# A change to a kernel

A Trainium2 kernel in Tile for eight cores. Each change is traced through the code before it is run; then its result is given, and at the end why.

## The inputs

From the reference program:

~~~python
D_MODEL = 1024
BATCH = 1
SEQ = 4096
DEPTH = 1
N_META = 16
N_Q_HEADS = 8
N_KV_HEADS = 2
HEAD_DIM = 64
Q_GROUP = N_Q_HEADS // N_KV_HEADS
ATTN_DIM = N_Q_HEADS * HEAD_DIM
KV_DIM = N_KV_HEADS * HEAD_DIM
WINDOW = 128
BLK = 128
PAD = BLK - N_META
N_BUCKETS = 32
MAX_DISTANCE = 128
CONV_CH = D_MODEL // 2
CONV_W = 3
IN_PROJ = ATTN_DIM + 2 * KV_DIM + 3 * CONV_CH
MIX_DIM = ATTN_DIM + CONV_CH
SPLITS = (ATTN_DIM, ATTN_DIM + KV_DIM, ATTN_DIM + 2 * KV_DIM,
          ATTN_DIM + 2 * KV_DIM + CONV_CH, ATTN_DIM + 2 * KV_DIM + 2 * CONV_CH)
N_GROUPS = 4
EXPERTS_PER_GROUP = 8
N_EXPERTS = N_GROUPS * EXPERTS_PER_GROUP
TOP_K = 2
D_EXPERT = D_MODEL // 2
MOE_BLK = 128
EPS = 1e-6
NEG_INF = -1e30
kernel_name = 'hymba_swa_sink_shortconv_hier_moe'
_drawn_inputs = setup_float32
def setup_float32(seed: int = 0) -> dict:
    key = jax.random.key(0)
    ks = jax.random.split(key, 20)
    f32 = jnp.float32
    def nrm(k, shape, scale):
        return jax.random.normal(k, shape, f32) * scale
    def gain(k, shape):
        return 1.0 + 0.02 * jax.random.normal(k, shape, f32)
    return {
        'x': nrm(ks[0], (BATCH, SEQ, D_MODEL), 1.0),
        'meta_tokens': nrm(ks[1], (N_META, D_MODEL), 1.0),
        'rel_bias': nrm(ks[2], (N_BUCKETS, N_Q_HEADS), 0.2),
        'mix_norm_g': gain(ks[3], (DEPTH, D_MODEL)),
        'w_in': nrm(ks[4], (DEPTH, D_MODEL, IN_PROJ), D_MODEL ** -0.5),
        'q_norm_g': gain(ks[5], (DEPTH, HEAD_DIM)),
        'k_norm_g': gain(ks[6], (DEPTH, HEAD_DIM)),
        'attn_sinks': nrm(ks[7], (DEPTH, N_Q_HEADS), 0.5),
        'conv_w': nrm(ks[8], (DEPTH, CONV_W, CONV_CH), CONV_W ** -0.5),
        'attn_out_norm_g': gain(ks[9], (DEPTH, ATTN_DIM)),
        'conv_out_norm_g': gain(ks[10], (DEPTH, CONV_CH)),
        'w_out': nrm(ks[11], (DEPTH, MIX_DIM, D_MODEL), MIX_DIM ** -0.5),
        'ffn_norm_g': gain(ks[12], (DEPTH, D_MODEL)),
        'w_group_router': nrm(ks[13], (DEPTH, D_MODEL, N_GROUPS), D_MODEL ** -0.5),
        'b_group_router': nrm(ks[14], (DEPTH, N_GROUPS), 0.01),
        'w_expert_router': nrm(ks[15], (DEPTH, D_MODEL, N_GROUPS, EXPERTS_PER_GROUP), D_MODEL ** -0.5),
        'b_expert_router': nrm(ks[16], (DEPTH, N_GROUPS, EXPERTS_PER_GROUP), 0.01),
        'w_gate': nrm(ks[17], (DEPTH, N_EXPERTS, D_MODEL, D_EXPERT), D_MODEL ** -0.5),
        'w_up': nrm(ks[18], (DEPTH, N_EXPERTS, D_MODEL, D_EXPERT), D_MODEL ** -0.5),
        'w_down': nrm(ks[19], (DEPTH, N_EXPERTS, D_EXPERT, D_MODEL), D_EXPERT ** -0.5),
    }
def setup_float32(seed=0):
    import zlib
    import numpy as np
    out = dict(_drawn_inputs(seed))
    spreads = {}
    factors = {'q_norm_g': 2.948,
     'k_norm_g': 2.941,
     'attn_sinks': 64.0,
     'attn_out_norm_g': 11.251,
     'conv_out_norm_g': 10.965,
     'b_group_router': 25.205,
     'b_expert_router': 21.337,
     'ffn_norm_g': 6.099}
    for name, (base, spread) in spreads.items():
        noise = np.random.default_rng([zlib.crc32(name.encode()), seed]).standard_normal(out[name].shape)
        drawn = base * np.exp(spread * noise) if base else spread * noise
        out[name] = __import__('jax').numpy.asarray(drawn.astype(out[name].dtype))
    for name, factor in factors.items():
        out[name] = (out[name] * factor).astype(out[name].dtype)
    return out
def setup_inputs():
    return {k: jnp.asarray(v).astype(jnp.bfloat16) for k, v in setup_float32(0).items()}
~~~

## The kernel

This version passes the check below. Parts that the changes do not touch are left out, as marked.

~~~python
import math
import ml_dtypes
import numpy as np
import concourse.bass as bass
from concourse import mybir
from concourse.libnrt import PhysicalAddress, get_dma_mask_from_physical, logical_to_physical_core_id
from concourse.kernels.custom_comms.mesh import tile_mesh_allgather_device, tile_mesh_alltoall_device
RG = [list(range(8))]
BF = mybir.dt.bfloat16
F32 = mybir.dt.float32
F16 = mybir.dt.float16
FR = mybir.dt.float32r
I32 = mybir.dt.int32
U32 = mybir.dt.uint32
AF = mybir.ActivationFunctionType
OP = mybir.AluOpType
# ... lines 17 to 22 stand in the diff
    return {}
def _bucket_table():
    n = np.arange(256)
    nf = np.maximum(n, 1).astype(np.float32)
    large = 16 + (np.log(nf / np.float32(16)) / math.log(128 / 16) * 16).astype(np.int32)
# ... lines 28 to 34 left out
def _place(specs, limit):
# ... lines 36 to 41 left out
        lambda n: (-specs[n][2], -specs[n][0]),
    ]
    orders = [sorted(specs, key=key) for key in keys]
# ... lines 45 to 51 stand in the diff
        for n in order:
            size, t0, t1 = specs[n]
            busy = sorted((offs[m], offs[m] + specs[m][0]) for m in offs if not (specs[m][2] < t0 or specs[m][1] > t1))
# ... lines 55 to 65 left out
class Mem:
    def __init__(self, pool, limit, table):
        self.pool, self.table = pool, table
        size = {}
        for n, (shape, dtype, t0, t1, bufs) in table.items():
# ... lines 71 to 74 left out
    def __call__(self, name):
        shape, dtype, t0, t1, bufs = self.table[name]
        off, per = self.offs[name], self.size[name][0] // bufs
        if bufs == 1:
            return self.pool.tile(list(shape), dtype, name=name, offset=off)
        return [self.pool.tile(list(shape), dtype, name=f"{name}_{i}", offset=off + i * per) for i in range(bufs)]
def kernel(tc, ins, outs):
# ... lines 82 to 84 left out
    pid = nc.partition_id()
# ... lines 86 to 88 left out
    bd = np.zeros((128, 128), np.float32)
    bd[:64, :64] = 1 / 64
    bd[64:, 64:] = 1 / 64
# ... lines 92 to 100 stand in the diff
    mrow = np.zeros((2, 512), np.float32)
    mrow[0, 0:112] = -1e30
    mrow[0, 256:368] = -1e30
    cf_d = nc.inline_tensor(cf_np)
# ... lines 105 to 108 left out
    pm_d = nc.inline_tensor(np.tril(np.ones((8, 8), np.float32), -1))
    toep_d = nc.dram_tensor("toep", [8, 384], BF)
# ... lines 111 to 117 stand in the diff
            tc.sbuf_pool(name="big", bufs=1) as bigp, tc.psum_pool(name="ps", bufs=1) as ps:
        table = {
# ... lines 120 to 123 left out
            "wqr": ([128, 8, 512], FR, 0, 1, 1),
            "wkr": ([128, 8, 256], FR, 0, 1, 1),
            "wv": ([128, 8, 128], BF, 0, 1.4, 1),
            "wr_": ([128, 8, 1536], BF, 0, 4, 1),
            "gb": ([128, 1024], BF, 0, 0.5, 1),
            "zt": ([128, 1024], BF, 0, 1.4, 1),
# ... lines 130 to 135 stand in the diff
            "vz": ([128, 5, 2, 192], F16, 0, 4.3, 1),
            "bias": ([128, 8, 256], BF, 0, 4.3, 1),
            "hnr": ([128, 8, 640], FR, 0, 1, 1),
            "hnh": ([128, 8, 640], F16, 0, 4, 1),
            "hn": ([128, 1024], FR, 0, 0.5, 2),
            "qT0": ([128, 4, 256], FR, 0.9, 3, 1),
            "qT1": ([128, 4, 256], FR, 0.9, 4.3, 1),
            "sq": ([128, 512], FR, 0.9, 1, 2),
            "rs": ([128, 512], F32, 0.9, 1, 2),
            "cT0": ([128, 4, 256], FR, 1.5, 3, 1),
            "cT1": ([128, 4, 256], FR, 3.5, 5, 1),
# ... lines 147 to 150 left out
            "wor": ([128, 8, 1024], FR, 0.95, 5, 1),
            "aT0": ([128, 4, 256], FR, 1.5, 3, 1),
            "aT1": ([128, 4, 256], FR, 3.5, 5, 1),
# ... lines 154 to 156 left out
            "ht0": ([128, 2, 1024], F32, 3, 10, 1),
            "ht1": ([128, 2, 1024], F32, 5, 10, 1),
# ... lines 159 to 165 stand in the diff
            "sg": ([128, 2, NX], F32, 5.6, 8, 2),
# ... lines 167 to 177 stand in the diff
            "vwu": ([128, 8, 128], BF, 8.2, 8.2, 1),
            "vwd": ([128, 1024], BF, 8.2, 8.2, 1),
# ... lines 180 to 186 left out
        for el, (tg, tu, td) in enumerate(((1.6, 1.6, 1.6), (1.6, 1.6, 4.1), (4.1, 4.1, 4.6), (4.6, 4.6, 5.6))):
# ... lines 188 to 190 left out
        M = Mem(bigp, 188 * KB, table)
        def big(shape=(128, 1024), dtype=F32, name="big"):
            return ps.tile(list(shape), dtype, name=name, tag="big", bufs=2)
        def mid(shape=(128, 512), dtype=F32, name="mid"):
            return ps.tile(list(shape), dtype, name=name, tag="mid", bufs=2)
        def cvp(shape=(128, 512), dtype=F32, name="cv"):
            return ps.tile(list(shape), dtype, name=name, tag="cv", bufs=2)
        sml = mid
# ... lines 199 to 204 left out
        rb = cst.tile([32, 8], BF, name="rb")
# ... lines 206 to 209 left out
        nc.scalar.dma_start(out=negs[:], in_=neg_d[:])
        pnz = (pid + 7) // 8
# ... lines 212 to 222 stand in the diff
        halo = nc.sync.dma_start(out=xh[:], in_=x32[bass.ds((pid * 4 - pnz).with_bounds(min_val=0, max_val=31), 1)].rearrange("o p d -> p (o d)"))
        nc.sync.dma_start(out=xh[112:128], in_=ins["meta_tokens"][:, :], cond=(pid < 1))
# ... lines 225 to 230 left out
            after(d_, [halo])
        nc.sync.dma_start(out=wkb[:], in_=w_in[:, :, 512:640])
# ... lines 233 to 239 stand in the diff
        nc.sync.dma_start(out=prow[12:16, :], in_=ins["conv_out_norm_g"][0].rearrange("(k p) -> k p", p=128))
        nc.sync.dma_start(out=prow[16:28, :], in_=ins["conv_w"][0].rearrange("w (k p) -> (w k) p", p=128))
        for j in range(2):
            nc.sync.dma_start(out=prow[28:29, j * 64:(j + 1) * 64], in_=ins["q_norm_g"][0:1, :])
            nc.sync.dma_start(out=prow[29:30, j * 64:(j + 1) * 64], in_=ins["k_norm_g"][0:1, :])
# ... lines 245 to 249 left out
        sinkb = cst.tile([128, 8], BF, name="sinkb")
        nc.sync.dma_start(out=sinkb[:], in_=ins["attn_sinks"][0].partition_broadcast(128))
        mr = M("mr")
        nc.sync.dma_start(out=mr[:], in_=mrow_d[:][bass.ds(pnz.with_bounds(min_val=0, max_val=1), 1)])
        pmask = cst.tile([128, 8], F32, name="pmask")
        nc.sync.dma_start(out=pmask[:], in_=pm_d[:][bass.ds(pid, 1)].rearrange("o e -> (o e)").partition_broadcast(128))
        brt = cst.tile([128, 36], BF, name="brt")
        nc.sync.dma_start(out=brt[:, 0:4], in_=ins["b_group_router"][0].partition_broadcast(128))
        nc.sync.dma_start(out=brt[:, 4:36], in_=ins["b_expert_router"][0].rearrange("g e -> (g e)").partition_broadcast(128))
        gfb = cst.tile([128, 1024], BF, name="gfb")
# ... lines 260 to 264 left out
        nc.gpsimd.memset(zt[:], 0.0)
        eps = cst.tile([128, 1], F32, name="eps")
# ... lines 267 to 275 stand in the diff
        nc.gpsimd.memset(vz[:], 0.0)
        bias = M("bias")
# ... lines 278 to 283 left out
        prm = cst.tile([128, 32], F32, name="prm")
        wrr = cst.tile([128, 8, 36], FR, name="wrr")
# ... lines 286 to 288 left out
        nc.vector.tensor_tensor(toe[:], pt_[0:8, 0:384], negs[:], op=OP.add)
        nc.sync.dma_start(out=toep_d[:], in_=toe[:])
        biasd = nc.sync.dma_start(out=bias[:], in_=bass.AP(toep_d, 0, [[1, 128], [384, 8], [1, 256]]))
        ss = cst.tile([128, 5], F32, name="ss")
        for n_, i in enumerate([1, 2, 3, 4, 0]):
            junk = sm.tile([128, 1024], BF, name="junk", bufs=1)
# ... lines 295 to 307 left out
        for b_ in range(2):
# ... lines 309 to 400 left out
        def load_w(el, which=(0, 1, 2), deps=()):
            ei = pid * 4 + el
            for i in which:
                src = ins[("w_gate", "w_up", "w_down")[i]]
# ... lines 405 to 412 left out
        ygs = M("yg")
        minep = [M(f"mine{p}") for p in range(2)]
        cmbs = M("cmb")
        def attention(part):
            aT = aTp[part]
            for bl in range(2):
                b = part * 2 + bl
                bs = slice(bl * 128, (bl + 1) * 128)
                for kv in range(2):
                    S = big([128, 2, 512])
# ... lines 423 to 441 left out
                    nc.vector.tensor_tensor(den[:], den[:], es[:], op=OP.add)
                    nc.vector.reciprocal(den[:], den[:])
                    for h in range(4):
                        nc.vector.tensor_scalar(p_[:, h], p_[:, h], den[:, h:h + 1], None, op0=OP.mult)
                    ptp = mid([128, 2, 2, 2, 128], F16)
# ... lines 447 to 449 left out
                    nc.scalar.copy(pts[:], ptp[:])
                    po = mid([128, 2, 128])
# ... lines 452 to 456 left out
                    nc.vector.tensor_tensor(aT[:, kv * 2:kv * 2 + 2, bs], po[:], prm[:, 8 + kv * 2:10 + kv * 2].unsqueeze(2).to_broadcast([128, 2, 128]), op=OP.mult)
                    nc.scalar.activation(asq[:, kv * 2:kv * 2 + 2, bs], po[:], AF.Square)
# ... lines 459 to 469 stand in the diff
            first = {}
            if part == 1:
                first[0], first[1] = cvp(), cvp()
                for w_, src, o_ in ((1, aT, 0), (0, cT, 4)):
                    for c in range(4):
                        nc.tensor.matmul(first[w_][:], src[:, c, bs], wor[:, o_ + c, hs_], start=c == 0, stop=c == 3)
            for which, sq_ in ((0, csq), (1, asq)):
                pss = mid([128, 2, 2])
                for t in range(2):
                    for c in range(4):
                        nc.tensor.matmul(pss[:, t], sq_[:, c, t * 128:(t + 1) * 128], ones_b[:, 0:2], start=c == 0, stop=c == 3)
                nc.scalar.activation(rn[:, which], pss[:, :, 0], AF.Ln, bias=eps[:], scale=1 / 512.)
                nc.scalar.activation(rn[:, which], rn[:, which], AF.Exp, scale=-0.5)
            for t in range(2):
                bs = slice(t * 128, (t + 1) * 128)
                for hf in range(2):
                    hs_ = slice(hf * 512, (hf + 1) * 512)
                    early = part == 1 and t == 0 and hf == 0
                    ppc = first[0] if early else mid()
# ... lines 489 to 496 left out
            for t in range(2):
# ... lines 498 to 505 left out
                hTr = hTrs[t]
# ... lines 507 to 515 left out
            for t in range(2):
# ... lines 517 to 519 left out
                nc.vector.scalar_tensor_tensor(lg[:, t, 0:4], pl[:, 0:4], r2s[part][t][:], brt[:, 0:4], op0=OP.mult, op1=OP.add)
                nc.vector.scalar_tensor_tensor(lg[:, t, 8:40], pl[:, 4:36], r2s[part][t][:], brt[:, 4:36], op0=OP.mult, op1=OP.add)
            yield
            yield from route(part, lg, hx)
        def make_hx(part, t):
            if part == 0:
                nc.gpsimd.tensor_tensor(hg[:], htp[part][:, t], gfb[:], op=OP.mult)
                nc.scalar.activation(hxp[part][:, t], hg[:], AF.Copy, scale=r2s[part][t][:])
                return
            nc.vector.scalar_tensor_tensor(hxp[part][:, t], htp[part][:, t], r2s[part][t][:], gfb[:], op0=OP.mult, op1=OP.mult)
        def route(part, lg, hx):
# ... lines 531 to 535 left out
            eif = R.tile([128, 2, 2], F32, name=f"eif{part}")
            for t in range(2):
                nc.vector.max(g8[:, t], lg[:, t, 0:8])
# ... lines 539 to 547 stand in the diff
            for t in range(2):
                nc.vector.max_index(ei8[:, t], e8[:, t], em[:, t])
            nc.vector.tensor_copy(eif[:], ei8[:, :, 0:2])
            oh1 = R.tile([128, 2, 2, 32], F32, name=f"oh1{part}")
            io_b = io32.unsqueeze(1).to_broadcast([128, 2, 32])
            for j in range(2):
                nc.vector.tensor_tensor(oh1[:, j], io_b, eif[:, :, j:j + 1].to_broadcast([128, 2, 32]), op=OP.is_equal)
            ohb = R.tile([128, 2, 32], BF, name=f"ohb{part}")
            nc.vector.tensor_tensor(ohb[:], oh1[:, 0], oh1[:, 1], op=OP.add)
            ge = R.tile([128, 2, 4], F32, name=f"ge{part}")
            gs = R.tile([128, 2], F32, name=f"gs{part}")
            nc.vector.tensor_tensor(ge[:], lg[:, :, 0:4], g8[:, :, 0:1].to_broadcast([128, 2, 4]), op=OP.subtract)
            nc.scalar.activation(ge[:], ge[:], AF.Exp)
            nc.vector.tensor_reduce(gs[:], ge[:], axis=AX.X, op=OP.add)
            d21 = R.tile([128, 2], F32, name=f"d21{part}")
            nc.vector.tensor_tensor(d21[:], e8[:, :, 1], e8[:, :, 0], op=OP.subtract)
# ... lines 564 to 566 left out
            nc.vector.scalar_tensor_tensor(t1[:], d21[:], 1.0, gs[:], op0=OP.add, op1=OP.mult)
            nc.vector.reciprocal(gate[:, 0], t1[:])
            nc.vector.tensor_tensor(gate[:, 1], gate[:, 0], d21[:], op=OP.mult)
            gates.append(gate)
            ohbs.append(ohb)
            ohs1.append(oh1)
            if part == 1:
# ... lines 574 to 614 stand in the diff
                for j in range(2):
                    i_ = nc.gpsimd.indirect_dma_start(
                        out=send_d[part][:], out_offset=bass.IndirectOffsetOnAxis(ap=rowi[:, j, t:t + 1], axis=0),
                        in_=hx[:, t], in_offset=None, bounds_check=NS - 1, oob_is_err=False)
# ... lines 619 to 652 stand in the diff
            nc.vector.tensor_tensor(gr[:], gr[:], rb_[:, 0, :].unsqueeze(2).to_broadcast([128, 4, 2]), op=OP.add)
# ... lines 654 to 670 stand in the diff
        def fetch_dma(part, el):
            for i in range(2):
                xg = xgs[el * 2 + i]
                g_ = nc.gpsimd.indirect_dma_start(
                    out=xg[:], out_offset=None, in_=recv_d[part][:],
                    in_offset=bass.IndirectOffsetOnAxis(ap=gris[part][1][:, el, i:i + 1], axis=0))
                for o_ in ysc[part]:
                    tc.declare_no_dep(g_.ins, o_.ins, reason="disjoint rows")
                xga[part].append((el, g_))
        def fetch_pe(el):
            for i in range(2):
                xp = mid([128, 8, 128], BF)
# ... lines 683 to 712 left out
        def down(part, el, regs):
# ... lines 714 to 716 left out
            for i in range(2):
                yt = yts[(el * 2 + i) % 4]
                for hf in range(2):
                    py = cvp()
                    hs_ = slice(hf * 512, (hf + 1) * 512)
# ... lines 722 to 725 left out
                i_ = nc.gpsimd.indirect_dma_start(
                    out=recv_d[part][:], out_offset=bass.IndirectOffsetOnAxis(ap=gris[part][0][:, el, i:i + 1], axis=0),
                    in_=yt[:], in_offset=None, bounds_check=NS - 1, oob_is_err=False)
                for o_ in ysc[part]:
                    tc.declare_no_dep(i_.ins, o_.ins, reason="disjoint rows")
                for (e_, o_) in xga[part]:
                    if e_ != el:
# ... lines 733 to 768 stand in the diff
                    gl = sm.tile([128, 2, 2], F32, name="gl")
                    nc.vector.tensor_reduce(gl[:], vgo[:], axis=AX.X, op=OP.add)
                    nc.vector.tensor_tensor(gate[:], gate[:], gl[:], op=OP.subtract)
                    nc.vector.tensor_tensor(vgt[:], vgo[:, 0], vgo[:, 1], op=OP.add)
                    for t in range(2):
                        nc.vector.scalar_tensor_tensor(vhx[:], ht[:, t], r2s[part][t][:], gfb[:], op0=OP.mult, op1=OP.mult)
                        vp = mid([128, 8, 128], BF)
                        for k in range(8):
                            nc.tensor.transpose(vp[:, k], vhx[:, k * 128:(k + 1) * 128], idb)
                        nc.vector.tensor_copy(vhT[:, :, t * 128:(t + 1) * 128], vp[:])
                    vwg, vwu, vwd, va, vsg = (M(n) for n in ("vwg", "vwu", "vwd", "va", "vsg"))
                    with tc.For_i(0, 32, 1) as e:
                        gcol = sm.tile([128, 2], F32, name="gcol")
                        nc.vector.tensor_copy(gcol[:].unsqueeze(2), vgt[:, :, bass.ds(e, 1)])
                        for c in range(4):
                            fs = slice(c * 128, (c + 1) * 128)
                            for (dst, nm) in ((vwg, "w_gate"), (vwu, "w_up")):
                                nc.sync.dma_start(out=dst[:], in_=ins[nm][0, bass.ds(e, 1), :, fs].rearrange("o (k p) f -> p (o k) f", p=128))
                            nc.sync.dma_start(out=vwd[:], in_=ins["w_down"][0, bass.ds(e, 1), fs].rearrange("o p d -> p (o d)"))
                            g_, u_ = cvp(), cvp()
                            for (o_, w_) in ((g_, vwg), (u_, vwu)):
                                for k in range(8):
                                    nc.tensor.matmul(o_[:, 0:256], w_[:, k], vhT[:, k], start=k == 0, stop=k == 7)
                            nc.scalar.activation(vsg[:], g_[:, 0:256], AF.Silu)
                            nc.vector.tensor_tensor(va[:], u_[:, 0:256], vsg[:], op=OP.mult)
                            for t in range(2):
                                for hf in range(2):
                                    hs_ = slice(hf * 512, (hf + 1) * 512)
                                    py = mid()
                                    nc.tensor.matmul(py[:], va[:, t * 128:(t + 1) * 128], vwd[:, hs_], start=True, stop=True)
                                    nc.vector.scalar_tensor_tensor(ht[:, t, hs_], py[:], gcol[:, t:t + 1], ht[:, t, hs_], op0=OP.mult, op1=OP.add)
# ... lines 800 to 803 left out
                tile_mesh_allgather_device(tc, vall[:], minep[0][:].rearrange("p t d -> p (t d)"), "R p f -> S p R f", replica_groups=RG)
                po_ = out[0].rearrange("(r q t p) d -> r q t p d", q=2, t=2, p=128)
                for r in range(8):
                    for t in range(2):
                        nc.sync.dma_start(out=po_[r, 0, t], in_=vall[:, r, t * 1024:(t + 1) * 1024], cond=(pid < 1))
        def comb_gather(part):
# ... lines 810 to 816 stand in the diff
            mine, ht, gate = minep[part], htp[part], gates[part]
            for t in range(2):
                nc.vector.scalar_tensor_tensor(cmbs[t][:], ygs[t * 2][:], gate[:, 0, t:t + 1], ht[:, t], op0=OP.mult, op1=OP.add)
                yield
                nc.vector.scalar_tensor_tensor(mine[:, t], ygs[t * 2 + 1][:], gate[:, 1, t:t + 1], cmbs[t][:], op0=OP.mult, op1=OP.add)
                yield
        def collect(part):
            mine, gds = minep[part], gath_d[part]
            with tc.collective(replica_groups=RG, shared_outs=[g_[:] for gs_ in gds for g_ in gs_] + [met_d[part][:]], sems=15) as cc:
                passed = cc.remote_sem_update_broadcast(cc.sems[14]).ins
                cc.wait_inc(cc.sems[14], passed.remote_sem_inc(), acquire=[met_d[part][:]])
                for arm in tc.SwitchCoreId([mybir.EngineType.Pool], n=512):
                    rank = arm.logical % 8
                    phys = [logical_to_physical_core_id(arm.logical - rank + r, arm.node_id_4, trn_type="TRN2") for r in range(8)]
                    masks = {r: get_dma_mask_from_physical(phys[r], phys[0]) for r in range(1, 8)}
                    for t in range(2):
                        if rank == 0:
                            for r in range(1, 8):
                                cc.wait_inc(cc.sems[t * 7 + r - 1], bin(masks[r]).count("1"), acquire=[gds[t][r - 1][:]])
                        else:
                            pa = PhysicalAddress.from_phys(phys[0])
                            cc.remote_dma(gds[t][rank - 1][:], mine[:, t], remote_sem=cc.sems[t * 7 + rank - 1], pid=pa.pnc, routing_id=pa.rid,
                                          dma_engine_mask=masks[rank])
        def store(part, t, chain=False, deps=(), ranks=range(8)):
# ... lines 841 to 847 left out
        def memset_late():
            for t_ in (yts[1], yts[3], *sgs, *gus):
                n_ = int(np.prod(t_.shape[1:]))
                dst = t_[:].rearrange({2: "p a -> p a", 3: "p a b -> p (a b)", 4: "p a b c -> p (a b c)"}[len(t_.shape)])
# ... lines 852 to 865 left out
        with tc.manual_schedule(engines={E_.PE, E_.Activation, E_.DVE, E_.Pool}):
# ... lines 867 to 907 left out
            ca = comb_add(0)
# ... lines 909 to 931 left out
~~~

## The check

Each version is built for the chip and then run in the instruction-level simulator with its race detector on. The run must end, and the outputs must be finite and agree with the reference within bounds. A version can fail by a data race, a semaphore race, a deadlock, NaN or inf, wrong values, a read of memory that it has not written, or a refusal by the build. The simulator fills memory that was never written with NaN and refuses most reads of bytes that still belong to an earlier tile. Tile gives a tile its slot at its first write; tiles of one tag take their slots in the order in which the code first writes them, while other ready work may be reordered; a deadlock over slots is found when the kernel is built.

## Change 1, to the kernel above

~~~diff
--- before.py
+++ after.py
@@ -17,6 +17,7 @@
 AX = mybir.AxisListType
 CAP = 128
 NX = 256
+SPLIT = (1, 2)
 KB = 1024
 EPS = 1e-6
 def input_shard_spec():
@@ -45,7 +46,7 @@
     rng = np.random.default_rng(0)
     for base in list(orders):
         for _ in range(60):
-            rank = {n: i + 6 * rng.random() for i, n in enumerate(base)}
+            rank = {n: i + 16 * rng.random() for i, n in enumerate(base)}
             orders.append(sorted(specs, key=rank.get))
     for order in orders:
         offs, top = {}, 0
@@ -92,9 +93,11 @@
     e32 = np.arange(32, dtype=np.float32)
     rowc = np.concatenate([e32, e32 // 8, (e32 // 4) * CAP])
     cf_np = np.concatenate([eye, bd, np.tile(rowc, (128, 1)), np.arange(256, dtype=np.float32)[None].repeat(128, 0)], 1)
-    cf_np = cf_np[:, :352 + 2].copy()
+    cf_np = cf_np[:, :352 + 2 + 64].copy()
     cf_np[:, 352] = np.arange(128)
     cf_np[:, 353] = np.arange(128) + 128
+    for t in range(2):
+        cf_np[:, 354 + t * 32:386 + t * 32] = (e32 // 4) * (CAP // 2) + t * 4 * CAP
     tri = np.triu(np.ones((128, 128), np.float32), 1)
     cb_np = np.concatenate([eye, eye[::-1], tri, np.ones((128, 128), np.float32)], 1).astype(bfn)
     oh, neg = _bucket_table()
@@ -111,7 +114,7 @@
     NS = 8 * CAP
     send_d = [nc.dram_tensor("send_d", [NS, 1024], BF)] * 2
     recv_d = [nc.dram_tensor(f"recv_d{p}", [NS, 1024], BF) for p in range(2)]
-    yrecv_d = [nc.dram_tensor(f"yrecv_d{p}", [NS, 1024], BF) for p in range(2)]
+    yrecv_d = [[nc.dram_tensor(f"yrecv_d{p}{i}", [NS // SPLIT[p], 1024], BF) for i in range(SPLIT[p])] for p in range(2)]
     met_d = [nc.dram_tensor(f"met_d{p}", [1, 16], BF) for p in range(2)]
     gath_d = [[[nc.dram_tensor(f"gath_d{p}{t}{r}", [128, 1024], BF) for r in range(1, 8)] for t in range(2)] for p in range(2)]
     with tc.sbuf_pool(name="cst", bufs=1) as cst, tc.sbuf_pool(name="small", bufs=2) as sm, \
@@ -130,6 +133,9 @@
             "wrt": ([128, 8, 36], BF, 0, 1.6, 1),
             "mr": ([1, 512], BF, 0, 2, 1),
             "toe": ([8, 384], BF, 0, 1, 1),
+            "prow": ([32, 128], BF, 0, 0.95, 1),
+            "bdr": ([128, 128], FR, 0, 1, 1),
+            "idr": ([128, 128], FR, 0, 0.5, 1),
             "ohs": ([32, 384], BF, 0, 1, 1),
             "negs": ([8, 384], F32, 0, 1, 1),
             "kT": ([128, 2, 640], FR, 0.9, 4.3, 1),
@@ -159,7 +165,7 @@
             "hx0": ([128, 2, 1024], BF, 3, 3.5, 1),
             "hx1": ([128, 2, 1024], BF, 5, 6.5, 1),
             "hg": ([128, 1024], F32, 3, 3.5, 1),
-            "hTr": ([128, 8, 128], FR, 3, 5, 2),
+            "hTr": ([128, 8, 128], FR, 3, 5.6, 2),
             "XT": ([128, 8, NX], BF, 5.6, 8, 4),
             "xg": ([128, 1024], BF, 4.1, 8, 8),
             "act": ([128, 4, NX], BF, 5.6, 8, 2),
@@ -167,11 +173,13 @@
             "yt": ([128, 1024], BF, 5.6, 8, 4),
             "yg": ([128, 1024], BF, 6.6, 10, 4),
             "vhx": ([128, 1024], BF, 8.1, 8.1, 1),
-            "vce": ([128, 8, 32], F32, 8.1, 8.1, 1),
-            "vpb": ([128, 8, 32], F32, 8.1, 8.1, 1),
+            "vce0": ([128, 8, 32], F32, 8.1, 8.1, 1),
+            "vce1": ([128, 8, 64], F32, 8.1, 8.1, 1),
+            "vpb0": ([128, 8, 32], F32, 8.1, 8.1, 1),
+            "vpb1": ([128, 8, 64], F32, 8.1, 8.1, 1),
             "vhT": ([128, 8, 256], BF, 8.1, 8.2, 1),
             "vgo": ([128, 2, 2, 32], F32, 8.1, 8.2, 1),
-            "vst": ([128, 32], F32, 8.1, 8.2, 1),
+            "vst": ([128, 2, 32], F32, 8.1, 8.2, 1),
             "vrk": ([128, 2, 32], F32, 8.1, 8.2, 1),
             "vgt": ([128, 2, 32], F32, 8.1, 8.2, 1),
             "vwg": ([128, 8, 128], BF, 8.2, 8.2, 1),
@@ -212,11 +220,12 @@
         xs = x[0, bass.ds(pid * 512, 512)].rearrange("(t p) d -> p t d", p=128)
         for t in range(4):
             nc.sync.dma_start(out=xts[t + 1], in_=xs[:, t])
-        cf = cst.tile([128, 354], F32, name="cf")
+        cf = cst.tile([128, 418], F32, name="cf")
         nc.sync.dma_start(out=cf[:], in_=cf_d[:])
         idf = cf[:, 0:128]
         io32, iog, drow = cf[:, 256:288], cf[:, 288:320], cf[:, 320:352]
         jcol = cf[:, 352:354]
+        drow2 = cf[:, 354:418].rearrange("p (t e) -> p t e", t=2)
         gb = M("gb")
         nc.sync.dma_start(out=gb[:], in_=ins["mix_norm_g"][0].partition_broadcast(128))
         x32 = x[0].rearrange("(b p) d -> b p d", p=128)
@@ -233,7 +242,7 @@
         cb = cst.tile([128, 512], BF, name="cb")
         nc.sync.dma_start(out=cb[:], in_=cb_d[:])
         idb, exch, tri_b, ones_b = cb[:, 0:128], cb[:, 128:256], cb[:, 256:384], cb[:, 384:512]
-        prow = cst.tile([32, 128], BF, name="prow")
+        prow = M("prow")
         nc.vector.memset(prow[:], 0.0)
         nc.sync.dma_start(out=prow[0:8, :], in_=ins["ffn_norm_g"][0].rearrange("(k p) -> k p", p=128))
         nc.sync.dma_start(out=prow[8:12, :], in_=ins["attn_out_norm_g"][0].rearrange("(k p) -> k p", p=128))
@@ -267,9 +276,9 @@
         nc.vector.memset(eps[:], EPS)
         idh = cst.tile([128, 128], F16, name="idh")
         nc.vector.tensor_copy(idh[:], idf)
-        idr = cst.tile([128, 128], FR, name="idr")
+        idr = M("idr")
         nc.vector.tensor_copy(idr[:], idf)
-        bdr = cst.tile([128, 128], FR, name="bdr")
+        bdr = M("bdr")
         nc.vector.tensor_copy(bdr[:], cf[:, 128:256])
         kT = M("kT")
         vz = M("vz")
@@ -459,11 +468,15 @@
         R = cst
         gates, rowis, gris, nis = [], [], [], []
         ohbs, ohs1, cnts, bses = [], [], [], []
-        lim = cst.tile([128, 2, 96], F32, name="lim")
+        lim = cst.tile([128, 256], F32, name="lim")
+        rkss = []
+        def own_base(part):
+            b_ = bses[part][:].rearrange("p q e -> p (q e)")
+            return b_.rearrange("p (t e) -> p t e", t=2) if SPLIT[part] == 2 else b_.unsqueeze(1).to_broadcast([128, 2, 32])
         r2s = [[], []]
         def outproj(part):
             aT, cT, ht, hx = aTp[part], cTp[part], htp[part], hxp[part]
-            lg = R.tile([128, 2, 40], F32, name=f"lg{part}")
+            lg = R.tile([128, 2, 40], F32, name="lg")
             nc.vector.memset(lg[:, :, 4:8], -3e38)
             rn = R.tile([128, 2, 2], F32, name=f"rn{part}")
             bs, hs_ = slice(0, 128), slice(0, 512)
@@ -539,9 +552,9 @@
             for t in range(2):
                 nc.vector.max_index(gi8[:, t], g8[:, t], lg[:, t, 0:8])
             nc.vector.tensor_copy(gif[:], gi8[:, :, 0])
-            msk = R.tile([128, 2, 32], F32, name=f"msk{part}")
+            msk = R.tile([128, 2, 32], F32, name="msk")
             nc.vector.tensor_tensor(msk[:], iog.unsqueeze(1).to_broadcast([128, 2, 32]), gif[:].unsqueeze(2).to_broadcast([128, 2, 32]), op=OP.not_equal)
-            em = R.tile([128, 2, 32], F32, name=f"em{part}")
+            em = R.tile([128, 2, 32], F32, name="em")
             nc.vector.scalar_tensor_tensor(em[:], msk[:], -1e30, lg[:, :, 8:40], op0=OP.mult, op1=OP.add)
             for t in range(2):
                 nc.vector.max(e8[:, t], em[:, t])
@@ -574,41 +587,49 @@
                 for t in range(2):
                     make_hx(part, t)
             yield
-            rk = mid([128, 3, 32])
+            ns = SPLIT[part]
+            cap = CAP // ns
+            rk = mid([128, 4, 32])
             nc.tensor.matmul(rk[:, 0], tri_b, ohb[:, 0], start=True, stop=True)
-            nc.tensor.matmul(rk[:, 1], tri_b, ohb[:, 1], start=True, stop=False)
-            nc.tensor.matmul(rk[:, 1], ones_b, ohb[:, 0], start=False, stop=True)
-            nc.tensor.matmul(rk[:, 2], ones_b, ohb[:, 0], start=True, stop=False)
-            nc.tensor.matmul(rk[:, 2], ones_b, ohb[:, 1], start=False, stop=True)
-            cnt = R.tile([128, 32], F32, name=f"cnt{part}")
-            nc.vector.tensor_copy(cnt[:], rk[:, 2])
+            nc.tensor.matmul(rk[:, 1], tri_b, ohb[:, 1], start=True, stop=ns == 2)
+            if ns == 1:
+                nc.tensor.matmul(rk[:, 1], ones_b, ohb[:, 0], start=False, stop=True)
+                nc.tensor.matmul(rk[:, 2], ones_b, ohb[:, 0], start=True, stop=False)
+                nc.tensor.matmul(rk[:, 2], ones_b, ohb[:, 1], start=False, stop=True)
+            else:
+                for t in range(2):
+                    nc.tensor.matmul(rk[:, 2 + t], ones_b, ohb[:, t], start=True, stop=True)
+            cnt = R.tile([128, ns * 32], F32, name=f"cnt{part}")
+            nc.vector.tensor_copy(cnt[:].rearrange("p (s e) -> p s e", s=ns), rk[:, 2:2 + ns])
             rks = R.tile([128, 2, 32], F32, name=f"rks{part}")
             nc.vector.tensor_copy(rks[:], rk[:, 0:2])
-            cntall = R.tile([128, 8, 32], F32, name=f"cntall{part}")
+            rkss.append(rks)
+            cntall = R.tile([128, 8, ns * 32], F32, name=f"cntall{part}")
             tile_mesh_allgather_device(tc, cntall[:], cnt[:], "R p f -> S p R f", replica_groups=RG)
             yield
-            bse = R.tile([128, 8, 4], F32, name=f"bse{part}")
-            c4 = cnt[:].rearrange("p (d e) -> p d e", e=4)
+            bse = R.tile([128, 8 * ns, 4], F32, name=f"bse{part}")
+            c4 = cnt[:].rearrange("p (q e) -> p q e", e=4)
             nc.vector.memset(bse[:], 0.0)
             nc.vector.tensor_copy(bse[:, :, 1:2], c4[:, :, 0:1])
             nc.vector.tensor_tensor(bse[:, :, 2:3], c4[:, :, 0:1], c4[:, :, 1:2], op=OP.add)
             nc.vector.tensor_tensor(bse[:, :, 3:4], bse[:, :, 2:3], c4[:, :, 2:3], op=OP.add)
             cnts.append(cntall)
             bses.append(bse)
-            pos = R.tile([128, 2, 32], F32, name=f"pos{part}")
-            nc.vector.tensor_tensor(pos[:], rks[:], bse[:].rearrange("p d e -> p (d e)").unsqueeze(1).to_broadcast([128, 2, 32]), op=OP.add)
-            pen = R.tile([128, 2, 32], F32, name=f"pen{part}")
-            nc.vector.tensor_scalar(pen[:], pos[:], float(CAP), 4096.0, op0=OP.is_ge, op1=OP.mult)
-            nc.vector.tensor_tensor(pos[:], pos[:], drow.unsqueeze(1).to_broadcast([128, 2, 32]), op=OP.add)
+            pos = R.tile([128, 2, 32], F32, name="pos")
+            nc.vector.tensor_tensor(pos[:], rks[:], own_base(part), op=OP.add)
+            pen = R.tile([128, 2, 32], F32, name="pen")
+            nc.vector.tensor_scalar(pen[:], pos[:], float(cap), 4096.0, op0=OP.is_ge, op1=OP.mult)
+            nc.vector.tensor_tensor(pos[:], pos[:], drow2 if ns == 2 else drow.unsqueeze(1).to_broadcast([128, 2, 32]), op=OP.add)
             nc.vector.tensor_tensor(pos[:], pos[:], pen[:], op=OP.add)
             rows = R.tile([128, 2, 2], F32, name=f"rows{part}")
-            tmp = sm.tile([128, 2, 2, 32], F32, name="tmp")
+            tmp = sm.tile([128, 2, 2, 32], F32, name="tmp", bufs=1)
             nc.vector.tensor_tensor(tmp[:], oh1[:], pos[:].unsqueeze(1).to_broadcast([128, 2, 2, 32]), op=OP.mult)
             nc.vector.tensor_reduce(rows[:], tmp[:], axis=AX.X, op=OP.add)
             rowi = R.tile([128, 2, 2], I32, name=f"rowi{part}")
             nc.vector.tensor_copy(rowi[:], rows[:])
             rowc_ = R.tile([128, 2, 2], I32, name=f"rowc{part}")
-            nc.vector.tensor_scalar(rowc_[:], rows[:], float(NS - 1), None, op0=OP.min)
+            for t in range(2):
+                nc.vector.tensor_scalar(rowc_[:, :, t], rows[:, :, t], float(-t * (NS // 2)) if ns == 2 else 0.0, float(NS // ns - 1), op0=OP.add, op1=OP.min)
             rowis.append(rowc_)
             sc = []
             for t in range(2):
@@ -619,34 +640,38 @@
                     for o_ in sc:
                         tc.declare_no_dep(i_.ins, o_.ins, reason="disjoint rows")
                     sc.append(i_)
-            tile_mesh_alltoall_device(tc, recv_d[part][:].flatten(), send_d[part][:].flatten(), "R (S c) -> S (R c)", replica_groups=RG)
+            for i in range(ns):
+                seg = slice(i * (NS // ns), (i + 1) * (NS // ns))
+                tile_mesh_alltoall_device(tc, recv_d[part][seg].flatten(), send_d[part][seg].flatten(), "R (S c) -> S (R c)", replica_groups=RG)
             yield
-            ca = cntall[:].rearrange("p o (d e) -> p o d e", e=4)[:, :, bass.ds(pid, 1)].rearrange("p o d e -> p o (d e)")
-            cr = R.tile([128, 8, 4], F32, name=f"cr{part}")
-            nc.vector.tensor_copy(cr[:], ca)
-            rb_ = R.tile([128, 9, 4], F32, name=f"rbs{part}")
+            Q = 8 * ns
+            cr = R.tile([128, Q, 4], F32, name=f"cr{part}")
+            for i in range(ns):
+                ca = cntall[:, :, i * 32:(i + 1) * 32].rearrange("p o (d e) -> p o d e", e=4)[:, :, bass.ds(pid, 1)].rearrange("p o d e -> p o (d e)")
+                nc.vector.tensor_copy(cr[:, i * 8:(i + 1) * 8], ca)
+            rb_ = R.tile([128, Q + 1, 4], F32, name=f"rbs{part}")
             nc.vector.memset(rb_[:], 0.0)
-            nc.vector.tensor_copy(rb_[:, 0:8, 1:2], cr[:, :, 0:1])
-            nc.vector.tensor_tensor(rb_[:, 0:8, 2:3], cr[:, :, 0:1], cr[:, :, 1:2], op=OP.add)
-            nc.vector.tensor_tensor(rb_[:, 0:8, 3:4], rb_[:, 0:8, 2:3], cr[:, :, 2:3], op=OP.add)
-            ce = R.tile([128, 8, 4], F32, name=f"ce{part}")
-            nc.vector.tensor_scalar(ce[:], rb_[:, 0:8], -1.0, float(CAP), op0=OP.mult, op1=OP.add)
+            nc.vector.tensor_copy(rb_[:, 0:Q, 1:2], cr[:, :, 0:1])
+            nc.vector.tensor_tensor(rb_[:, 0:Q, 2:3], cr[:, :, 0:1], cr[:, :, 1:2], op=OP.add)
+            nc.vector.tensor_tensor(rb_[:, 0:Q, 3:4], rb_[:, 0:Q, 2:3], cr[:, :, 2:3], op=OP.add)
+            ce = R.tile([128, Q, 4], F32, name=f"ce{part}")
+            nc.vector.tensor_scalar(ce[:], rb_[:, 0:Q], -1.0, float(cap), op0=OP.mult, op1=OP.add)
             nc.vector.tensor_scalar(ce[:], ce[:], 0.0, None, op0=OP.max)
             nc.vector.tensor_tensor(ce[:], ce[:], cr[:], op=OP.min)
-            dl = R.tile([128, 8, 4], F32, name=f"dl{part}")
-            nc.vector.memset(rb_[:, 8:9], 8192.0)
-            nc.vector.tensor_tensor(dl[:], rb_[:, 1:9], rb_[:, 0:8], op=OP.subtract)
-            nc.vector.scalar_tensor_tensor(dl[:], dl[:], float(CAP), ce[:], op0=OP.add, op1=OP.subtract)
-            ca_, cb_ = ce, R.tile([128, 8, 4], F32, name=f"cumb{part}")
-            cc_ = R.tile([128, 8, 4], F32, name=f"cumc{part}")
-            for (src, dst, s_) in ((ce, cb_, 1), (cb_, cc_, 2), (cc_, cb_, 4)):
+            dl = R.tile([128, Q, 4], F32, name=f"dl{part}")
+            nc.vector.memset(rb_[:, Q:Q + 1], 8192.0)
+            nc.vector.tensor_tensor(dl[:], rb_[:, 1:Q + 1], rb_[:, 0:Q], op=OP.subtract)
+            nc.vector.scalar_tensor_tensor(dl[:], dl[:], float(cap), ce[:], op0=OP.add, op1=OP.subtract)
+            cb_ = R.tile([128, Q, 4], F32, name=f"cumb{part}")
+            cc_ = R.tile([128, Q, 4], F32, name=f"cumc{part}")
+            for (src, dst, s_) in ((ce, cb_, 1), (cb_, cc_, 2), (cc_, cb_, 4), (cb_, cc_, 8))[:2 + ns]:
                 nc.vector.tensor_copy(dst[:, 0:s_], src[:, 0:s_])
-                nc.vector.tensor_tensor(dst[:, s_:8], src[:, s_:8], src[:, 0:8 - s_], op=OP.add)
-            cum = cb_
-            le = R.tile([128, 4, 2, 8], F32, name=f"le{part}")
-            nc.vector.tensor_tensor(le[:], cum[:].rearrange("p o e -> p e o").unsqueeze(2).to_broadcast([128, 4, 2, 8]),
-                                    jcol.unsqueeze(1).unsqueeze(3).to_broadcast([128, 4, 2, 8]), op=OP.is_le)
-            nc.vector.tensor_tensor(le[:], le[:], dl[:].rearrange("p o e -> p e o").unsqueeze(2).to_broadcast([128, 4, 2, 8]), op=OP.mult)
+                nc.vector.tensor_tensor(dst[:, s_:Q], src[:, s_:Q], src[:, 0:Q - s_], op=OP.add)
+            cum = cb_ if ns == 1 else cc_
+            le = R.tile([128, 4, 2, Q], F32, name=f"le{part}")
+            nc.vector.tensor_tensor(le[:], cum[:].rearrange("p o e -> p e o").unsqueeze(2).to_broadcast([128, 4, 2, Q]),
+                                    jcol.unsqueeze(1).unsqueeze(3).to_broadcast([128, 4, 2, Q]), op=OP.is_le)
+            nc.vector.tensor_tensor(le[:], le[:], dl[:].rearrange("p o e -> p e o").unsqueeze(2).to_broadcast([128, 4, 2, Q]), op=OP.mult)
             gr = R.tile([128, 4, 2], F32, name=f"gr{part}")
             nc.vector.tensor_reduce(gr[:], le[:], axis=AX.X, op=OP.add)
             nc.vector.tensor_tensor(gr[:], gr[:], jcol.unsqueeze(1).to_broadcast([128, 4, 2]), op=OP.add)
@@ -654,17 +679,19 @@
             gri = R.tile([128, 4, 2], I32, name=f"gri{part}")
             nc.vector.tensor_copy(gri[:], gr[:])
             ni = R.tile([128, 4], I32, name=f"ni{part}")
-            nc.vector.tensor_scalar(ni[:], cum[:, 7], 4.0, float(NX), op0=OP.max, op1=OP.min)
+            nc.vector.tensor_scalar(ni[:], cum[:, Q - 1], 4.0, float(NX), op0=OP.max, op1=OP.min)
             nb = R.tile([128, 4], I32, name=f"nb{part}")
-            nc.vector.tensor_scalar(nb[:], cum[:, 7], 129.0, 510.0, op0=OP.is_ge, op1=OP.mult)
+            nc.vector.tensor_scalar(nb[:], cum[:, Q - 1], 129.0, 510.0, op0=OP.is_ge, op1=OP.mult)
             nc.vector.tensor_scalar(nb[:], nb[:], 2.0, None, op0=OP.add)
             nis.append((ni, nb))
             gci = R.tile([128, 4, 2], I32, name=f"gci{part}")
             nc.vector.tensor_scalar(gci[:], gr[:], float(NS - 1), None, op0=OP.min)
             gris.append((gri, gci))
-            nc.vector.tensor_reduce(lim[:, part, 0:64], cntall[:].rearrange("p o (d e) -> p (o d) e", e=4), axis=AX.X, op=OP.add)
-            nc.vector.tensor_reduce(lim[:, part, 64:96], cntall[:].rearrange("p o f -> p f o"), axis=AX.X, op=OP.add)
-            nc.vector.tensor_scalar(lim[:, part, 64:96], lim[:, part, 64:96], float(CAP - NX), None, op0=OP.add)
+            l0, nf = part * 96, 64 * ns
+            nc.vector.tensor_reduce(lim[:, l0:l0 + nf], cntall[:].rearrange("p o (q e) -> p (o q) e", e=4), axis=AX.X, op=OP.add)
+            nc.vector.tensor_reduce(lim[:, l0 + nf:l0 + nf + 32], cntall[:].rearrange("p o (s f) -> p (o s) f", s=ns).rearrange("p q f -> p f q"), axis=AX.X, op=OP.add)
+            nc.vector.tensor_scalar(lim[:, l0:l0 + nf], lim[:, l0:l0 + nf], float(-cap), None, op0=OP.add)
+            nc.vector.tensor_scalar(lim[:, l0 + nf:l0 + nf + 32], lim[:, l0 + nf:l0 + nf + 32], float(-NX), None, op0=OP.add)
         ysc = {0: [], 1: []}
         xga = {0: [], 1: []}
         xcnt = [0]
@@ -733,36 +760,41 @@
                         tc.declare_no_dep(i_.ins, o_.ins, reason="disjoint rows")
                 ysc[part].append(i_)
         def give_back(part):
-            tile_mesh_alltoall_device(tc, yrecv_d[part][:].flatten(), recv_d[part][:].flatten(), "R (S c) -> S (R c)", replica_groups=RG)
+            h = NS // SPLIT[part]
+            for i, y_ in enumerate(yrecv_d[part]):
+                tile_mesh_alltoall_device(tc, y_[:].flatten(), recv_d[part][i * h:(i + 1) * h].flatten(), "R (S c) -> S (R c)", replica_groups=RG)
         def spill():
             fm = cst.tile([128, 1], F32, name="fm")
-            nc.vector.tensor_reduce(fm[:], lim[:].rearrange("p a b -> p (a b)"), axis=AX.X, op=OP.max)
+            nc.vector.tensor_reduce(fm[:], lim[:], axis=AX.X, op=OP.max)
             fi = cst.tile([128, 1], I32, name="fi")
-            nc.vector.tensor_scalar(fi[:], fm[:], float(CAP + 1), None, op0=OP.is_ge)
+            nc.vector.tensor_scalar(fi[:], fm[:], 0.5, None, op0=OP.is_ge)
             E_ = mybir.EngineType
             any_ = nc.values_load(fi[0:1, 0:1], engines=(E_.PE, E_.Activation, E_.DVE, E_.Pool, E_.SP), min_val=0, max_val=1)
             with tc.If(any_ > 0):
                 for part in range(2):
                     ht, gate, ohb, oh1, cntall = htp[part], gates[part], ohbs[part], ohs1[part], cnts[part]
-                    vhx, vhT, vgo, vgt, vst, vrk, vce, vpb = (M(n) for n in ("vhx", "vhT", "vgo", "vgt", "vst", "vrk", "vce", "vpb"))
-                    c4, p4, e4 = (t_[:].rearrange("p o (d e) -> p (o d) e", e=4) for t_ in (cntall, vpb, vce))
+                    vhx, vhT, vgo, vgt, vst, vrk, vce, vpb = (M(n) for n in ("vhx", "vhT", "vgo", "vgt", "vst", "vrk", f"vce{part}", f"vpb{part}"))
+                    ns = SPLIT[part]
+                    cap, rk = CAP // ns, rkss[part]
+                    c4, p4, e4 = (t_[:].rearrange("p o (q e) -> p (o q) e", e=4) for t_ in (cntall, vpb, vce))
                     nc.vector.memset(vpb[:], 0.0)
                     for e in range(1, 4):
                         nc.vector.tensor_tensor(p4[:, :, e:e + 1], p4[:, :, e - 1:e], c4[:, :, e - 1:e], op=OP.add)
-                    nc.vector.tensor_scalar(vce[:], vpb[:], -1.0, float(CAP), op0=OP.mult, op1=OP.add)
+                    nc.vector.tensor_scalar(vce[:], vpb[:], -1.0, float(cap), op0=OP.mult, op1=OP.add)
                     nc.vector.tensor_scalar(vce[:], vce[:], 0.0, None, op0=OP.max)
                     nc.vector.tensor_tensor(vce[:], vce[:], cntall[:], op=OP.min)
-                    nc.vector.tensor_tensor(vce[:], vce[:], pmask[:].unsqueeze(2).to_broadcast([128, 8, 32]), op=OP.mult)
-                    nc.vector.tensor_reduce(vst[:], vce[:].rearrange("p o f -> p f o"), axis=AX.X, op=OP.add)
-                    rk = mid([128, 2, 32])
-                    nc.tensor.matmul(rk[:, 0], tri_b, ohb[:, 0], start=True, stop=True)
-                    nc.tensor.matmul(rk[:, 1], tri_b, ohb[:, 1], start=True, stop=False)
-                    nc.tensor.matmul(rk[:, 1], ones_b, ohb[:, 0], start=False, stop=True)
-                    own = bses[part][:].rearrange("p d e -> p (d e)").unsqueeze(1).to_broadcast([128, 2, 32])
-                    nc.vector.tensor_tensor(vrk[:], rk[:], vst[:].unsqueeze(1).to_broadcast([128, 2, 32]), op=OP.add)
+                    if ns == 2:
+                        tot = sm.tile([128, 32], F32, name="tot")
+                        nc.vector.tensor_reduce(tot[:], vce[:, :, 0:32].rearrange("p o f -> p f o"), axis=AX.X, op=OP.add)
+                    nc.vector.tensor_tensor(vce[:], vce[:], pmask[:].unsqueeze(2).to_broadcast([128, 8, ns * 32]), op=OP.mult)
+                    for i in range(ns):
+                        nc.vector.tensor_reduce(vst[:, i], vce[:, :, i * 32:(i + 1) * 32].rearrange("p o f -> p f o"), axis=AX.X, op=OP.add)
+                    if ns == 2:
+                        nc.vector.tensor_tensor(vst[:, 1], vst[:, 1], tot[:], op=OP.add)
+                    nc.vector.tensor_tensor(vrk[:], rk[:], vst[:] if ns == 2 else vst[:, 0:1].to_broadcast([128, 2, 32]), op=OP.add)
                     nc.vector.tensor_scalar(vrk[:], vrk[:], float(NX), None, op0=OP.is_ge)
-                    nc.vector.tensor_tensor(vgt[:], rk[:], own, op=OP.add)
-                    nc.vector.tensor_scalar(vgt[:], vgt[:], float(CAP), None, op0=OP.is_ge)
+                    nc.vector.tensor_tensor(vgt[:], rk[:], own_base(part), op=OP.add)
+                    nc.vector.tensor_scalar(vgt[:], vgt[:], float(cap), None, op0=OP.is_ge)
                     nc.vector.tensor_tensor(vrk[:], vrk[:], vgt[:], op=OP.max)
                     nc.vector.tensor_tensor(vgo[:], oh1[:], vrk[:].unsqueeze(1).to_broadcast([128, 2, 2, 32]), op=OP.mult)
                     nc.vector.tensor_tensor(vgo[:], vgo[:], gate[:].unsqueeze(3).to_broadcast([128, 2, 2, 32]), op=OP.mult)
@@ -810,7 +842,7 @@
             for t in range(2):
                 for j in range(2):
                     g_ = nc.gpsimd.indirect_dma_start(
-                        out=ygs[t * 2 + j][:], out_offset=None, in_=yrecv_d[part][:],
+                        out=ygs[t * 2 + j][:], out_offset=None, in_=yrecv_d[part][t if SPLIT[part] == 2 else 0][:],
                         in_offset=bass.IndirectOffsetOnAxis(ap=rowis[part][:, j, t:t + 1], axis=0))
             return g_
         def comb_add(part):
~~~

### Trace

1. The hunks, in the diff's order.
   - `SPLIT = (1, 2)`; the placement search's random spread goes from 6 to 16.
   - `cf` grows from 354 to 418 columns, with `drow2` in 354:418.
   - `yrecv_d` becomes nested lists: one [1024,1024] tensor for part 0 and two [512,1024] for part 1.
   - `prow`, `bdr` and `idr` move from `cst` to placed tiles; `hTr` lives to 5.6; `vce`/`vpb` go per part; `vst` gains a dimension.
   - `lim` becomes [128,256]; `rkss` and `own_base` are new; `lg`, `msk`, `em`, `pos`, `pen` share one tag across the parts; `tmp` drops to one buffer.
   - `route` counts, ranks and addresses per half for part 1 and issues two all-to-alls; `give_back`, `spill` and `comb_gather` follow.

2. Constants. The full row is 128+128+96+256 = 608 columns, cut to 418. Columns 352 and 353 are rewritten as before. For t=0, columns 354:386 hold `(e//4)*64`; for t=1, columns 386:418 hold `(e//4)*64 + 512`. The tile is 418 wide and its DMA copies all of it. The view `p (t e)` with t=2 gives [128,2,32]. Each half therefore has 8 destinations of 64 rows, 512 in all, which is `NS // 2`.

3. Does `cst` plus `small` still fit? The bytes per partition removed are:
   - `prow` 256, `bdr` 512, `idr` 512
   - second `lg` 320
   - second `msk`, `em`, `pos`, `pen` 4×256
   - one `tmp` 512

   That is 3136. The bytes added are:
   - `cf` 256, `lim` 256
   - part 1 `cnt` 128, `cntall` 1024, `bse` 128, `cr` 128, `rbs` 128
   - `ce`/`dl`/`cumb`/`cumc` 512, `le` 256
   - `tot` in two buffers 256

   That is 3072, so these pools do not grow. In the placed pool, `prow`, `bdr` and `idr` take 1280 bytes at the beginning, `hTr` holds its 8 KiB until 5.6, and the spill tiles gain 4 KiB at 8.1. The table is partly left out, so no total against 188 KiB can be formed.

4. Do the lifetimes of the moved tiles cover their readers? `idr` ends at 0.5, like `hn`, the FR tile alive in that phase. `bdr` ends at 1, like `sq` and `rs`. `prow` ends at 0.95. Each is written in full before use: the two copies cover 128 columns, and the memset covers `prow` before its DMAs. The reader lines are left out; nothing printed reads them later. The later printed transposes use `idb`.

5. Can part 1's `lg` overwrite part 0's while it is still needed? All reads of `lg` (`max`, `max_index`, `em`, `ge`) come before the first yield of `route`. For part 0 the scatter of `hx0`, whose life ends at 3.5, comes after those reads. `outproj(1)` consumes `aT1`, born at 3.5. The memset of part 1 thus falls after the last read of part 0 if the table's phases match the left-out driver. The printed readers of `lg`, and those of `msk`, `em`, `pos`, `pen` and `tmp`, are VectorE instructions, and Tile makes a reused slot wait for its release. No wait cycle shows.

6. The rank PSUM tile is [128,4,32] fp32, 512 bytes in one bank. With ns=2 the four groups each open and close with one matmul: the strict triangle on `ohb[:,0]`, then on `ohb[:,1]`, then the two totals. With ns=1 the second and third groups have two consecutive matmuls each. The Trainium skill (PSUM page) says a first matmul clears the bank's written bits but not its data. Each group is complete before the next start, so finished sums survive. Slice `2:2+ns` reads two written quarters for ns=2, and one for ns=1. Quarter 3 is never read for ns=1.

7. Sender addresses. For part 1 `cnt` is laid out s*32 + d*4 + e, so q = s*8 + d. `bse` is [128,16,4], and `own_base` views its 64 values as [128,2,32]; `bses.append` precedes the call. A token of t=1 for destination 7, position 63, gets 448+512+63 = 1023. Position 64 is penalised by 4096 and skipped by the bounds check. The penalty is tested before `drow2` is added. `rowc_` subtracts 512 for t=1 and clamps to 511, which is in range for its [512,1024] tensor. For part 0 it adds 0 and clamps to 1023.

8. All-to-all shapes. Each segment has 512 rows, S=8, so 64 rows per peer. Segment i, source o lands at row i*512 + o*64 = 64*(i*8+o). `give_back` applies the same exchange per segment and restores the sender's local row. All scatters precede both exchanges in code. Every row of `recv_d1` is written by one of the two, and every row of both `yrecv_d1` tensors by its own. The shared `send_d` keeps its tracked dependency between the parts.

9. Receiver scan with Q=16. `cr[:, 0:8]` takes half 0 and `cr[:, 8:16]` takes half 1, matching q. The scan runs shifts 1 (`ce`→`cb_`), 2 (`cb_`→`cc_`), 4 (`cc_`→`cb_`), 8 (`cb_`→`cc_`), so the inclusive sum of 16 is in `cc_`, which is chosen. With ns=1, `[:3]` ends in `cb_`. At block q the added delta is 64 + rb[q+1] − rb[q] − ce[q], which turns the running index into row 64*(q+1) + rb[q+1] + remainder. The final 8192 pushes absent indices out of bounds. `ni` reads index Q−1. The shapes of `le` agree at [128,4,2,16].

10. Could the clamped gather row 1023 collide with a scatter exempted by `declare_no_dep`? Row 1023 holds data only if core 7's second half sends at least 64 assignments to one destination. The mean is 128*2/8 = 32 with a spread near 6, so this is unlikely.

11. `lim` and spill. Part 0 fills 0:64 and 64:96; part 1 fills 96:224 and 224:256, so the whole width is written before the reduce. Subtracting cap and NX, then testing at 0.5, means "over the limit". In spill, order among arrivals is all of half 0 and then half 1: `vst[:,1]` adds `tot`, taken before `pmask` multiplies `vce`. `rkss` keeps ranks per half for part 1 and across halves for part 0, matching the old matmuls. All of these are legal VectorE SBUF operands.

12. `comb_gather` picks tensor t for part 1, indexed by the reduced row, and the sole tensor for part 0. The row matches steps 7 and 8. Printed uses of `yrecv_d` are all adapted. Whether the extra collectives need more semaphores is not shown: their helper is left out, and no printed line shows a limit.

13. Weighing: addresses, counts and lifetimes close. The riskiest new access is the gather from `yrecv_d[1][t]`, closed by the `-t * (NS // 2)` line and the per-segment `give_back`. What remains is placement within 188 KiB and the unseen driver order. The forecast is a pass.

Verdict before the run: it passes the check (chance of passing: 77 in 100).

### Result

The version passed the check.

## Why change 1 passed

A near version deadlocked:

~~~text
concourse.bass_interp.DeadlockException: Deadlock detected!
Tile XT_0_532 (needed by I-1598, InstTensorCopy from kernel.py::712) is waiting for a slot of tag 'offset=163840 bytes=4096 bufs=1 align_bytes=32' of pool 'big' (bufs=1); live tiles on the bytes of that tag's free slots: hTr_0_518.
Tile mid_1609 (needed by I-1610, InstMatmult from kernel.py::532) is waiting for a slot of tag 'mid' (without tag= or offset=, a tile's tag is its name) of pool 'ps' (bufs=2); all of that tag's slots are held by mid_1589, mid_1599.
If the tiles on a line above must be live at the same time, raise bufs= for their tag or give some of them another tag.
[cut]
~~~

From that version to this one:

~~~diff
--- before.py
+++ after.py
@@ -47,5 +47,5 @@
     for base in list(orders):
         for _ in range(60):
-            rank = {n: i + 6 * rng.random() for i, n in enumerate(base)}
+            rank = {n: i + 16 * rng.random() for i, n in enumerate(base)}
             orders.append(sorted(specs, key=rank.get))
     for order in orders:
@@ -166,5 +166,5 @@
             "hx1": ([128, 2, 1024], BF, 5, 6.5, 1),
             "hg": ([128, 1024], F32, 3, 3.5, 1),
-            "hTr": ([128, 8, 128], FR, 3, 5, 2),
+            "hTr": ([128, 8, 128], FR, 3, 5.6, 2),
             "XT": ([128, 8, NX], BF, 5.6, 8, 4),
             "xg": ([128, 1024], BF, 4.1, 8, 8),
~~~

The change could most easily have broken in byte placement, between `hTr` and `XT`. `_place` treats two tiles as simultaneous unless `specs[m][2] < t0 or specs[m][1] > t1`. With `hTr` at 3 to 5 and `XT` at 5.6 to 8 they may share bytes; with `hTr` ending at 5.6, 5.6 < 5.6 is false, so they get disjoint bytes.

The near version shows what that prevents. `XT_0_532` waits for bytes held by `hTr_0_518`. `mid_1609` waits for a `mid` slot, both held by `mid_1589` and `mid_1599`. Likely these two are `xp` tiles of `fetch_pe`, whose copies into `XT` would free them, and `mid_1609` is the router logits tile, whose matmul must read `hTr` before it is released. That closes a cycle. The rule comes from the message and the `_place` test: tiles whose real use overlaps may share bytes unless their declared lifetimes overlap, and if they do share, the later tile waits, which deadlocks when that wait closes a cycle.

The spread of 16 alters only the orders tried, likely so that a placement fits with the longer `hTr`; the two edits were not run apart. The kernel before the change also ends `hTr` at 5. It likely escaped because its table gave another placement; its offsets are not printed.

On a chip. No chip run of this version is shown, and a pass in the simulator leaves that open.

The trace in hindsight. The forecast was right, but no step decided the real risk. Step 3 treats `hTr` only as space, and step 5's "No wait cycle shows" concerns `lg` and its kin; `hTr` against `XT` and the `mid` slots is never tested. Step 13 names the `yrecv_d` gather as riskiest instead.

Step 3's "gain 4 KiB" is 4224 bytes: 4096 for `vce`/`vpb`, 128 for `vst`. Step 4's "the FR tile alive in that phase" is false: `wqr`, `wkr` and `hnr` are FR and alive then too.

Steps 4, 5 and 12 rest on left-out readers, driver or helper; step 10's mean of 32 assumes even routing. The pass settles placement, driver order and semaphore supply for this build and input; it does not prove row 1023 safe for other routing.

To carry over. When a change adds tiles to a lifetime-based placement, check each neighbouring tile's declared end against its last reader in the schedule, and whether that reader needs a PSUM slot held by work waiting for the same bytes.
